# A change to a kernel

A Trainium2 kernel in Tile. Each change is traced through the code before it is run; then its result is given, and at the end why.

## The inputs

From the reference program:

~~~python
D_MODEL = 1024
BATCH = 1
SEQ = 1024
DEPTH = 1
D_MIX = D_MODEL
POOL_WINDOWS = (2, 4, 8, 16)
POOL_GROUPS = len(POOL_WINDOWS)
POOL_CH = 64
POOL_WIDTH = POOL_GROUPS * POOL_CH
MAX_WIN = max(POOL_WINDOWS)
HGRN_WIDTH = D_MIX - POOL_WIDTH
HGRN_HEAD_DIM = 128
HGRN_HEADS = HGRN_WIDTH // HGRN_HEAD_DIM
CHUNK = 64
D_FF = 4 * D_MODEL
RMS_EPS = 1e-5
IN_WIDTH = POOL_WIDTH + 4 * HGRN_WIDTH
kernel_name = "hymba_pool_hgrn2_hybrid"
_drawn_inputs = setup_inputs
def setup_inputs(seed: int = 0) -> dict:
    key = jax.random.key(seed)
    ks = jax.random.split(key, 12)
    f32 = jnp.float32
    x = jax.random.normal(ks[0], (BATCH, SEQ, D_MODEL), f32)
    norm_mix_g = 1.0 + 0.05 * jax.random.normal(ks[1], (DEPTH, D_MODEL), f32)
    w_in = jax.random.normal(ks[2], (DEPTH, D_MODEL, IN_WIDTH), f32) * D_MODEL ** -0.5
    pool_w = jax.random.normal(ks[3], (DEPTH, POOL_GROUPS, POOL_CH, POOL_CH), f32) * POOL_CH ** -0.5
    pool_scale = 1.0 + 0.1 * jax.random.normal(ks[4], (DEPTH, POOL_WIDTH), f32)
    hgrn_lb_logits = 0.5 * jax.random.normal(ks[5], (DEPTH, HGRN_WIDTH), f32)
    hgrn_norm_g = 1.0 + 0.05 * jax.random.normal(ks[6], (DEPTH, HGRN_WIDTH), f32)
    w_out = jax.random.normal(ks[7], (DEPTH, D_MIX, D_MODEL), f32) * D_MIX ** -0.5
    norm_mlp_g = 1.0 + 0.05 * jax.random.normal(ks[8], (DEPTH, D_MODEL), f32)
    w_up = jax.random.normal(ks[9], (DEPTH, D_MODEL, D_FF), f32) * D_MODEL ** -0.5
    w_down = jax.random.normal(ks[10], (DEPTH, D_FF, D_MODEL), f32) * D_FF ** -0.5
    final_norm_g = 1.0 + 0.05 * jax.random.normal(ks[11], (D_MODEL,), f32)
    return {"x": x, "norm_mix_g": norm_mix_g, "w_in": w_in, "pool_w": pool_w,
            "pool_scale": pool_scale, "hgrn_lb_logits": hgrn_lb_logits,
            "hgrn_norm_g": hgrn_norm_g, "w_out": w_out, "norm_mlp_g": norm_mlp_g,
            "w_up": w_up, "w_down": w_down, "final_norm_g": final_norm_g}
def setup_inputs(seed=0):
    import zlib
    import numpy as np
    out = dict(_drawn_inputs(seed))
    spreads = {}
    factors = {}
    for name, (base, spread) in spreads.items():
        noise = np.random.default_rng([zlib.crc32(name.encode()), seed]).standard_normal(out[name].shape)
        drawn = base * np.exp(spread * noise) if base else spread * noise
        out[name] = __import__('jax').numpy.asarray(drawn.astype(out[name].dtype))
    for name, factor in factors.items():
        out[name] = (out[name] * factor).astype(out[name].dtype)
    return out
~~~

## The kernel

This version passes the check below. Parts that the changes do not touch are left out, as marked.

~~~python
from contextlib import ExitStack
import numpy as np
import concourse.bass as bass
import concourse.tile as tile
from concourse import mybir
from concourse.masks import make_identity
from concourse._compat import with_exitstack
F32 = mybir.dt.float32
F32R = mybir.dt.float32r
BF16 = mybir.dt.bfloat16
U8 = mybir.dt.uint8
AF = mybir.ActivationFunctionType
ALU = mybir.AluOpType
P = 128
S = 1024
D = 1024
NT = S // P
KT = D // P
POOL_W = 256
HW = 768
NH = 6
D_FF = 4096
EPS = 1e-5
WINDOWS = (2, 4, 8, 16)
PAD = 16
FILL = 160
STAGES = ("near", "middle", "far", "keys", "updates", "output")
LAGS = {48: (5, 14, 8, 4, 1, 9), 64: (6, 19, 10, 0, 16, 10), 96: (6, 19, 10, 0, 18, 14)}
LAGS = {steps: dict(zip(STAGES, lags)) for steps, lags in LAGS.items()}
FIRST_LAG = 9
WARM_UP = 8
MIX_ORDER = (2, 3, 4, 5, 6, 0, 1, 7)
LEVELS = (1, 2, 4, 8, 16, 32)
TRIO = 3
FIRST_ORDER = (1, 2, 5, 6, 3, 7, 4)
ORDER = (1, 5, 6, 3, 7, 2, 4)
DOWN_ORDER = (1, 5, 3, 6, 7, 2, 4)
UP_GROUPS = D_FF // (4 * P)
DOWN_GROUPS = UP_GROUPS // 2
def storage_tile(chunk):
    return chunk // 2 + chunk % 2 * (NT // 2)
def storage_rows():
    order = np.empty((NT, P), np.int64)
    for c in range(NT):
        chunk = np.arange(c * P, (c + 1) * P)
        order[storage_tile(c)] = chunk[::-1] if c % 2 else chunk
    return order.reshape(S)
@with_exitstack
# ... lines 49 to 67 left out
):
    nc = tc.nc
    pe, act, dve, pool = nc.tensor, nc.scalar, nc.vector, nc.gpsimd
    const = ctx.enter_context(tc.tile_pool(name="const", bufs=1))
    small = ctx.enter_context(tc.tile_pool(name="small", bufs=4))
    filler = ctx.enter_context(tc.tile_pool(name="filler", bufs=1))
    filler.tile([P, FILL], U8, name="filler")
    big = ctx.enter_context(tc.tile_pool(name="big", bufs=4))
    psd = tc.alloc_tile_pool(name="psd", bufs=3, space=bass.MemoryType.PSUM)
    pss = tc.alloc_tile_pool(name="pss", bufs=2, space=bass.MemoryType.PSUM)
    psm = tc.alloc_tile_pool(name="psm", bufs=3, space=bass.MemoryType.PSUM)
    dram = ctx.enter_context(tc.tile_pool(name="dram", bufs=1, space=bass.MemoryType.DRAM))
    def spill(shape, name):
        return dram.tile(shape, F32, name=name, tag=name)
    def dense_ps(name):
        return psd.tile([P, 512], F32, tag="dense", name=name)
    def score_ps(name):
        return pss.tile([P, 512], F32, tag="score", name=name)
    def misc_ps(name):
        return psm.tile([P, 512], F32, tag="misc", name=name)
    ident = const.tile([P, P], F32, name="ident")
    make_identity(nc, ident)
    nhalf = const.tile([P, NT], F32, name="nhalf")
    pool.memset(nhalf, -0.5)
    junk = const.tile([P, 512], BF16, name="junk")
    def bcast_row(row, name):
        t = const.tile([P, D], F32, tag="gb", name=name)
        nc.sync.dma_start(t, row.partition_broadcast(P))
        return t
    def split(hi, lo, src):
        act.copy(hi, src)
        dve.tensor_tensor(out=lo, in0=src, in1=hi.bitcast(F32), op=ALU.subtract)
    def mm3(ps, lhs, rhs, start, stop, goes_on=False):
        (lh, ll), (rh, rl) = lhs, rhs
        pe.matmul(ps, lh, rh, start=start, stop=False, skip_group_check=goes_on)
        pe.matmul(ps, lh, rl, start=False, stop=False, skip_group_check=goes_on)
        pe.matmul(ps, ll, rh, start=False, stop=stop, skip_group_check=goes_on)
    def rstd_of(ss, n, width, small, name):
        ms = small.tile([P, n], F32, tag="ms", name=f"ms_{name}")
        dve.tensor_scalar(ms, ss, 1.0 / width, EPS, op0=ALU.mult, op1=ALU.add)
        r = small.tile([P, n], F32, tag="rstd", name=f"rstd_{name}")
        pool.tensor_tensor(out=r, in0=ms, in1=nhalf[:, :n], op=ALU.pow)
        return r
    def transposed(src, hi, lo, col, name):
        for b in range(2):
            pt = misc_ps(f"pt_{name}_{b}")
            for j in range(4):
                pe.transpose(pt[:, j * P:(j + 1) * P], src[:, (4 * b + j) * P:(4 * b + j + 1) * P], ident)
            pv = pt.rearrange("p (j t) -> p j t", j=4)
            split(hi[:, 4 * b:4 * b + 4, col:col + P], lo[:, 4 * b:4 * b + 4, col:col + P], pv)
    B = 32
    def blocks_turned(dst, src):
        dve.transpose(dst, src.rearrange("p n (b i) -> p b n i", i=B))
    def blocks_moved(dst, src, name):
        n = src.shape[2] * B
        t = spill([P, 4 * n], name)
        nc.sync.dma_start(t, src.rearrange("p b n i -> p (b n i)"))
        tv = t.rearrange("(a j) (b x) -> b j a x", a=4, b=4)
        for b in range(4):
            nc.sync.dma_start(dst[b * B:(b + 1) * B], tv[b])
    def big_pair(name):
        return [
            tuple(big.tile([P, KT, 512], F32R, tag="big", name=f"{name}_{part}{h}") for part in ("hi", "lo"))
            for h in range(2)
        ]
    wring = {"raw": [], "split": [], "n": 0}
    wring["split"] += [ctx.enter_context(tc.tile_pool(name="wsplit", bufs=4))]
    wraw = tc.alloc_tile_pool(name="wraw", bufs=2)
    wring["raw"] += [wraw]
    def load_w(src, shape, name, queue=nc.sync, raw=None, parts=split):
        n = wring["n"]
        wring["n"] += 1
        if raw is None:
            raw = wring["raw"][n % len(wring["raw"])].tile([P, *shape], F32, tag="raw", name=f"raw_{name}")
        queue.dma_start(raw, src)
        pool_ = wring["split"][n % len(wring["split"])]
        hi = pool_.tile([P, *shape], F32R, tag="whi", name=f"whi_{name}")
        lo = pool_.tile([P, *shape], F32R, tag="wlo", name=f"wlo_{name}")
        parts(hi, lo, raw)
        return hi, lo
    w_in_v = w_in[0].rearrange("(j p) c -> p j c", p=P)
    w_up_v = w_up[0].rearrange("(j p) c -> p j c", p=P)
    mixp = tc.alloc_tile_pool(name="mixp", bufs=2, side="right")
    def mix_tile(n, name):
        return mixp.tile([P, S], F32, tag="mix" if n < NH - 2 else "late", name=name, bufs=NH - 2 if n < NH - 2 else 2)
    mix = [None] * KT
    with ExitStack() as pa:
        cmix = pa.enter_context(tc.tile_pool(name="cmix", bufs=1))
        dmask = cmix.tile([P, 32], U8, name="dmask")
        lmask = cmix.tile([P, (len(LEVELS) - 1) * 2, 16], U8, name="lmask")
        ones = cmix.tile([P, 32], F32, name="ones")
        pconst = cmix.tile([P, 2, PAD + 1], F32, name="pconst")
        g1 = cmix.tile([P, KT], F32, name="g1")
        pscale = cmix.tile([P, 2], F32, name="pscale")
        hg = cmix.tile([P, NH], F32, name="hg")
        lbl = cmix.tile([P, NH], F32, name="lbl")
        lb = cmix.tile([P, NH], F32, name="lb")
        om = cmix.tile([P, NH], F32, name="om")
        pw = cmix.tile([P, 2, 64], F32, name="pw")
        pws = [cmix.tile([P, 2, P], F32R, name=f"pw_{part}") for part in ("hi", "lo")]
        ha = pa.enter_context(tc.tile_pool(name="ha", bufs=2))
        HALF = S // 2
        V0 = POOL_W + 2 * HW
        def strided(t, offset, dims):
            ap = t[:, :] if len(t.shape) == 2 else t.rearrange("p a b -> p (a b)")
            return bass.AP(ap.tensor, ap.offset + offset, [ap.ap[0], *[list(d) for d in dims]])
        def queries(t, m):
            return strided(t, m, [(HALF - m, 2), (2 * m, HALF // (2 * m)), (1, m)])
        def keys(t, m):
            return strided(t, 0, [(HALF + m, 2), (2 * m, HALF // (2 * m)), (1, m)])
        def sibling(t, of_keys, m):
            n = HALF // m
            off, step = (1, n - 1) if of_keys else (0, n + 1)
            return strided(t, off, [(step, 2), (2, n // 2), (0, m)])
        VC = TRIO * P
        def v_weights(trio):
            c0 = V0 + trio * VC
            return [load_w(w_in_v[:, 2 * b:2 * b + 2, c0:c0 + VC], [2, VC], f"v{trio}_{b}") for b in range(KT // 2)]
        warm = small.tile([P, 1], F32, tag="ss", name="warm")
# ... lines 187 to 192 left out
        def load_rows(i):
            t = mix_tile(i % NH, f"xn_{i}")
            nc.sync.dma_start(t, x[0, i * P:(i + 1) * P, :])
            return t
        scores = ha.tile([P, NT, P], F32, name="scores", tag="scores", bufs=1)
        within = ha.tile([P, NT, 32], F32, name="within", tag="within", bufs=1)
        hT = big_pair("hT")
        vts = {}
# ... lines 201 to 204 left out
        rms_col = const.tile([P, NT], F32, name="rms_col")
        rms_row = const.tile([P, S], F32, tag="gb", name="rms_row")
        def xt_hi(h, j):
            act.activation(hT[h][0][:, j, :], xts[h, j], AF.Copy, scale=g1[:, j:j + 1])
        def xt_lo(h, j):
            dve.scalar_tensor_tensor(
                out=hT[h][1][:, j, :], in0=xts[h, j], scalar=g1[:, j:j + 1], in1=hT[h][0][:, j, :].bitcast(F32),
                op0=ALU.mult, op1=ALU.subtract,
            )
        def load_xt(h, tags):
            for j in range(KT):
                if j % 2 == 0:
                    t = ha.tile([P, 2, HALF], F32, tag=tags[j // 2][0], name=f"xt_{h}_{j // 2}", bufs=tags[j // 2][1])
                nc.sync.dma_start(t[:, j % 2, :], x_t_v[:, j, h * HALF:(h + 1) * HALF])
                xts[h, j] = t[:, j % 2, :]
                yield j
        def first_V(h, ws, place):
            banks = [(score_ps if i == 3 else place)(f"ps_v0_{h}_{i}") for i in range(4)]
            for j in range(KT):
                (wh, wl), b = ws[j // 2], j % 2
                for parts in (((0, wh), (0, wl)), ((1, wh),)):
                    for i in range(4):
                        for part, w in parts:
                            pe.matmul(
                                banks[i][:, :VC], hT[h][part][:, j, i * P:(i + 1) * P], w[:, b, :],
                                start=j == 0 and part == 0 and w is wh, stop=j == KT - 1 and part == 1,
                            )
                yield
            return banks
        def row_scales(h, tiles):
            ss = small.tile([P, 4], F32, tag="sso", name=f"ssx_{h}")
            for i, t in enumerate(tiles):
                squares = ha.tile([P, D], BF16, tag="pair", name=f"squares_{h}_{i}", bufs=3)
                act.activation(squares, t, AF.Square, accum_out=ss[:, i:i + 1])
                yield
            ms = small.tile([P, 4], F32, tag="ms", name=f"msx_{h}")
# ... lines 241 to 243 left out
            rb = ha.tile([P, 4, P], F32, tag="pair", name=f"rb_{h}", bufs=3)
            dve.tensor_copy(rb, r[:, :, None].to_broadcast([P, 4, P]))
            yield
            pt = score_ps(f"pt_rms_{h}")
# ... lines 248 to 250 left out
        def finish(work):
            while True:
                try:
                    next(work)
                except StopIteration as end:
                    return end.value
        def values(trio):
            for hd in range(TRIO * trio, TRIO * (trio + 1)):
                vts[hd] = ha.tile([P, NT, P], F32, tag="V", name=f"V_{hd}", bufs=4)
# ... lines 260 to 273 left out
        def scaled_V(trio, ps, i):
            for n in range(TRIO):
                act.activation(
                    vts[TRIO * trio + n][:, i, :], ps[:, n * P:(n + 1) * P], AF.Copy, scale=rms_col[:, i:i + 1]
                )
        def col_tile(c0, name, raw=None, parts=split):
            return load_w(w_in_v[:, :, c0:c0 + P], [KT, P], name, raw=raw, parts=parts)
        def dense_T(dst, w, h, name):
            ps = dense_ps(f"ps_{name}_{h}")
            for j in range(KT):
                mm3(ps, (w[0][:, j, :], w[1][:, j, :]), (hT[h][0][:, j, :], hT[h][1][:, j, :]), j == 0, j == KT - 1)
                yield
            rv, pv = rms_row[:, h * HALF:(h + 1) * HALF], ps
            if len(dst.shape) == 3:
                rv, pv = rv.rearrange("p (c t) -> p c t", t=P), pv.rearrange("p (c t) -> p c t", t=P)
            dve.tensor_tensor(out=dst, in0=pv, in1=rv, op=ALU.mult)
            return ps
        def gated(t, w, h, name, weights=None):
            sl = t[:, h * HALF:(h + 1) * HALF]
            ps = yield from dense_T(sl, w, h, name)
            act.activation(ps, sl, AF.Sigmoid)
            if weights is None:
                dve.tensor_tensor(out=sl, in0=ps, in1=sl, op=ALU.mult)
            else:
                dve.scalar_tensor_tensor(out=sl, in0=ps, scalar=weights, in1=sl, op0=ALU.mult, op1=ALU.mult)
        def forget(f, k, w, h, hd):
            f, k = (t[:, h * HALF:(h + 1) * HALF] for t in (f, k))
            yield from dense_T(k, w, h, f"f{hd}")
            act.activation(f, k, AF.Sigmoid)
            act.activation(k, k, AF.Sigmoid, scale=-1.0)
            act.mul(k, k, om[:, hd:hd + 1])
            pool.tensor_scalar(f, f, om[:, hd:hd + 1], lb[:, hd:hd + 1], op0=ALU.mult, op1=ALU.add)
        def head_tiles(hd):
            return [ha.tile([P, S], F32, tag=tag, name=f"{tag}_{hd}", bufs=1 if tag == "F" else 2) for tag in "QFK"]
        def gate_input(hd):
            return ha.tile([P, S], F32, tag="G", name=f"g_{hd}", bufs=1)
        def q_weights(hd, raw=None, parts=split):
            return col_tile(POOL_W + hd * P, f"q_{hd}", raw, parts)
        def f_weights(hd, raw=None, parts=split):
            return col_tile(POOL_W + HW + hd * P, f"f{hd}", raw, parts)
        def early_raw(tag, name):
            return ha.tile([P, KT, P], F32, tag=tag, name=f"raw_{name}", bufs=1)
        def column_sums(ps, terms, cols):
            for g in range(4):
                pe.matmul(ps[g * 32:(g + 1) * 32, cols], ones, terms[:, :, g, :], start=True, stop=True)
        def hgrn(hd, q, f, k, vt):
            sc = scores
            d0 = ha.tile([P, S], F32, tag="pair", name=f"d0_{hd}", bufs=3)
            dve.tensor_tensor(out=d0, in0=q, in1=k, op=ALU.mult)
            dve.tensor_tensor(out=q, in0=q, in1=f, op=ALU.mult)
            d1 = ha.tile([P, HALF], F32, tag="pair", name=f"d1_{hd}", bufs=3)
# ... lines 325 to 327 left out
            dec = ha.tile([P, S], F32, tag="T", name=f"dec_{hd}", bufs=1)
            t_m, off = deepen(q, k, f, dec, 0, 1)
            def pairs_of(m):
                kq = ha.tile([P, 2, HALF], F32, tag="pair", name=f"kq_{hd}_{m}", bufs=3)
                ks, qs = kq[:, 0, :], kq[:, 1, :].rearrange("p (a j x) -> p a j x", a=2, x=P // 2)
                act.copy(qs.rearrange("p a j (n m) -> p a (j n) m", m=m), queries(q, m))
                act.copy(strided(ks, 0, [(m, 2), (2 * m, HALF // (2 * m)), (1, m)]), keys(k, m))
                return ks, qs
            def products_of(m, ks, qs, ps, off):
                w = max(32, 2 * m)
                for c in range(NT // 2):
                    for g in range(P // w):
                        pe.matmul(
                            strided(ps[g * w:(g + 1) * w], off + c * w // 2, [(2 * w, 2), (1, w // 2)]),
                            ks[:, c * P + g * w:c * P + (g + 1) * w], qs[:, :, c, g * w // 2:(g + 1) * w // 2],
                            start=True, stop=True,
                        )
            def take(m, ps, off):
                dve.copy_predicated(
                    strided(within, m, [(P - m, 2), (32, NT // 2), (2 * m, 16 // m), (1, m)]),
                    strided(lmask, 32 * LEVELS.index(m), [(16, 2), (0, NT // 2), (m, 16 // m), (1, m)]),
                    ps[:, off:off + 128].rearrange("p (a j n m) -> p a j n m", a=2, j=NT // 2, m=m),
                )
            ps = score_ps(f"sc_{hd}_near")
# ... lines 352 to 356 left out
            dve.copy_predicated(
                within, dmask[:, None, :].to_broadcast([P, NT, 32]), ps[:, :256].rearrange("p (c x) -> p c x", x=32)
            )
            take(1, ps, 256)
            take(2, ps, 384)
            kqs = []
            for m in (4, 8, 16):
                t_m, off = deepen(q, k, t_m, dec, off, m // 2)
                kqs.append(pairs_of(m))
            yield "middle"
            ps = score_ps(f"sc_{hd}_middle")
            for n, m in enumerate((4, 8, 16)):
# ... lines 369 to 371 left out
            for g in range(4):
                pr = slice(g * 32, (g + 1) * 32)
                act.copy(sc[pr, :, pr], within[pr])
            t_m, off = deepen(q, k, t_m, dec, off, 16)
            kq = pairs_of(32)
            t_m, off = deepen(q, k, t_m, dec, off, 32)
            yield "far"
            ps = score_ps(f"sc_{hd}_32")
            products_of(32, *kq, ps, 0)
# ... lines 381 to 390 left out
                pe.matmul(
                    ps[a:a + 64, i * 64:(i + 1) * 64], k[:, i * P + a:i * P + a + 64],
                    q[:, i * P + 64 - a:i * P + P - a], start=True, stop=True,
                )
            act.copy(sc[:64, :4, 64:], ps[:64, :256].rearrange("p (c t) -> p c t", c=4))
            act.copy(sc[64:, 4:, :64], ps[64:, 256:].rearrange("p (c t) -> p c t", c=4))
            t_m, off = deepen(q, k, t_m, dec, off, 64)
            kn = ha.tile([P, NT, P], F32, tag="Kn", name=f"kn_{hd}", bufs=1)
            st = ha.tile([P, NT, P], F32, tag="S", name=f"st_{hd}", bufs=1)
            yield "keys"
            by_blocks = hd in (TRIO - 1, TRIO)
            if by_blocks:
                turned = ha.tile([P, 4, NT - 1, B], F32, tag="pair", name=f"turned_k_{hd}", bufs=3)
                blocks_turned(turned, k[:, :(NT - 1) * P].rearrange("p (c t) -> p c t", t=P))
                kb = kn.rearrange("p c t -> p (c t)")[:, :(NT - 1) * P].rearrange("p (a x) -> p a x", a=4)
                blocks_moved(kb, turned, f"k_{hd}")
            for b in range(0 if by_blocks else 2):
                pt = misc_ps(f"ptk_{hd}_{b}")
                for c in range(4 - b):
# ... lines 410 to 414 left out
            for b in range(2):
                pu = misc_ps(f"pu_{hd}_{b}")
                for c in range(4 - b):
                    i = 4 * b + c
                    cs = slice(c * P, (c + 1) * P)
                    if not by_blocks:
                        pe.matmul(pu[:, cs], kn[:, i, :], vt[:, i, :], start=True, stop=True)
                        continue
# ... lines 423 to 425 left out
            for c in range(NT - 1):
                i, nxt = storage_tile(c), storage_tile(c + 1)
                u = pus[i // 4][:, (i % 4) * P:(i % 4 + 1) * P]
                if c == 0:
                    dve.tensor_copy(st[:, nxt, :], u)
                else:
                    dve.scalar_tensor_tensor(
                        out=st[:, nxt, :], in0=st[:, i, :], scalar=t_m[:, i:i + 1], in1=u, op0=ALU.mult, op1=ALU.add,
                    )
            yield "output"
            on = ha.tile([P, NT, P], F32, tag="Kn", name=f"on_{hd}", bufs=1)
            for b in range(2):
# ... lines 438 to 443 left out
                ss = small.tile([P, 4], F32, tag="sso", name=f"sso_{hd}_{b}")
                for c in range(4):
                    act.activation(junk[:, :P], po[:, c * P:(c + 1) * P], AF.Square, accum_out=ss[:, c:c + 1])
                r = rstd_of(ss, 4, P, small, f"o_{hd}_{b}")
                dve.tensor_tensor(
                    out=on[:, 4 * b:4 * b + 4, :], in0=po.rearrange("p (c t) -> p c t", c=4),
                    in1=r[:, :, None].to_broadcast([P, 4, P]), op=ALU.mult,
                )
            if hd == NH - 1:
                return on
            turned = ha.tile([P, 4, NT, B], F32, tag="S", name=f"turned_{hd}", bufs=1)
            blocks_turned(turned, on)
            ont = ha.tile([P, 4, NT * B], F32, tag="Kn", name=f"onT_{hd}", bufs=1)
            blocks_moved(ont, turned, f"on_{hd}")
            return ont
        def deepen(q, k, t_m, dec, off, m):
            n = S // (2 * m)
            dve.tensor_tensor(out=queries(q, m), in0=queries(q, m), in1=sibling(t_m, False, m), op=ALU.mult)
            dve.tensor_tensor(out=keys(k, m), in0=keys(k, m), in1=sibling(t_m, True, m), op=ALU.mult)
            tv = t_m.rearrange("p (n two) -> p n two", two=2)
            nxt = dec[:, off:off + n]
            dve.tensor_tensor(out=nxt, in0=tv[:, :, 0], in1=tv[:, :, 1], op=ALU.mult)
            return nxt, off + n
        def mixed(hd, on, gate, place=misc_ps):
            t = mix_tile(hd, f"mix_{2 + hd}")
            mix[2 + hd] = t
            if hd < NH - 1:
                by_quarter = "p (c a i) -> p a c i"
                dve.tensor_tensor(
                    out=t.rearrange(by_quarter, a=4, i=B), in0=on.rearrange("p a (c i) -> p a c i", i=B),
                    in1=gate.rearrange(by_quarter, a=4, i=B), op=ALU.mult,
                )
                return
            for b in range(2):
                pt = place(f"pto_{hd}_{b}")
                for c in range(4):
                    pe.transpose(pt[:, c * P:(c + 1) * P], on[:, 4 * b + c, :], ident)
                sl = slice(b * 512, (b + 1) * 512)
                dve.tensor_tensor(out=t[:, sl], in0=pt, in1=gate[:, sl], op=ALU.mult)
        def by_chunk(ap, h):
            v = ap.rearrange("p (c two t) -> p c two t", two=2, t=P)[:, :, h, :]
            return v[:, :, ::-1] if h else v
        def pool_input(kt, wins):
            u = ha.tile([P, S], F32, tag="GQ"[kt], name=f"u_{kt}", bufs=1 + kt)
            w = col_tile(kt * P, f"pool{kt}")
            ready_w["g"] = gate_weights(NH - 2 + kt)
            for h in range(2):
                yield from dense_T(by_chunk(u, h), w, h, f"pool{kt}")
# ... lines 492 to 506 left out
            parts = [wring["split"][0].tile([P, S], F32R, tag=f"w{part}", name=f"w{part}_win_{kt}") for part in ("hi", "lo")]
# ... lines 508 to 511 left out
        def pool_output(kt, u):
            t = ha.tile([P, S], F32, tag="V", name=f"mix_{kt}", bufs=4)
            for b in range(2):
                ps = score_ps(f"psp_{kt}_{b}")
                mm3(ps, [w[:, kt, :] for w in pws], [part[:, b * 512:(b + 1) * 512] for part in u], True, True)
                for h in range(2):
                    c0 = h * 512 + b * 256
                    act.mul(
                        t[:, c0:c0 + 256].rearrange("p (c t) -> p c t", t=P), by_chunk(ps, h), pscale[:, kt:kt + 1]
                    )
            mix[kt] = t
        def gate_weights(hd):
            return col_tile(POOL_W + 3 * HW + hd * P, f"g_{hd}")
        def gate(hd):
            gates[hd] = g = gate_input(hd)
            wg = ready_w.pop("g", None) or gate_weights(hd)
            for h in range(2):
                yield from gated(g, wg, h, f"g_{hd}", hg[:, hd:hd + 1])
        def beside(hd):
            if hd == TRIO:
                yield from gate(hd - 1)
            if hd + 1 < NH:
                heads[hd + 1] = q, f, k = head_tiles(hd + 1)
                wq = ready_w.pop("q", None) or q_weights(hd + 1)
                for h in range(2):
                    yield from gated(q, wq, h, f"q_{hd + 1}")
                wf = ready_w.pop("f", None) or f_weights(hd + 1)
                for h in range(2):
                    yield from forget(f, k, wf, h, hd + 1)
            if hd == TRIO - 1:
                yield from dense_V(1)
            elif hd + 2 < NH:
                yield from gate(hd)
            elif hd + 1 < NH:
                pooled[0] = yield from pool_input(0, [mix_tile(NH - 1, f"win{n}_0") for n in range(2)])
            else:
                wins = [ha.tile([P, S], F32, tag=tag, name=f"win{tag}_1", bufs=n) for tag, n in (("K", 2), ("F", 1))]
                yield from gate(hd - 1)
                pool_output(0, pooled[0])
                pooled[1] = yield from pool_input(1, wins)
                work = gate(hd)
                for _ in range(KT + KT // 2):
                    yield next(work)
                pool_output(1, pooled[1])
                yield from work
        heads, gates, pooled, ready_w, xts, w0 = {}, {}, {}, {}, {}, []
        def steps(work, n=KT):
            for _ in range(n):
                next(work)
        later = []
        def put_off(*split_of):
            later.append(split_of)
        with tc.manual_schedule(engines={mybir.EngineType.PE, mybir.EngineType.DVE, mybir.EngineType.Activation}):
            for j in load_xt(0, (("Q", 2), ("Q", 2), ("K", 2), ("K", 2))):
                xt_hi(0, j)
                if j % 2 == 0:
                    raw = wraw.tile([P, 2, VC], F32, tag="raw", name=f"raw_v0_{j // 2}")
                    w0.append([wring["split"][0].tile([P, 2, VC], F32R, tag=f"w{part}", name=f"w{part}_v0_{j // 2}") for part in ("hi", "lo")])
                n = 1 if j < 2 else 2 if j % 2 == 0 else 0
                if n:
                    ks = slice(j % 2, j % 2 + n)
# ... lines 573 to 586 left out
            mx = small.tile([P, NH], F32, tag="lbt", name="lb_shift")
            dve.tensor_tensor(out=mx, in0=lbl, in1=lbl, op=ALU.subtract)
            ex = small.tile([P, NH], F32, tag="lbt", name="lb_exp")
            act.activation(ex, mx, AF.Exp)
            rc = small.tile([P, NH], F32, tag="lbt", name="lb_rcp")
            dve.reciprocal(rc, ex)
            sm = small.tile([P, NH], F32, tag="lbt", name="lb_soft")
            dve.tensor_tensor(out=sm, in0=ex, in1=rc, op=ALU.mult)
            dve.tensor_tensor(out=lb, in0=sm, in1=sm, op=ALU.subtract)
            dve.tensor_scalar(om, lb, -1.0, 1.0, op0=ALU.mult, op1=ALU.add)
            heads[0] = q, f, k = head_tiles(0)
            values(0)
            scales = [row_scales(h, xns[4 * h:4 * h + 4]) for h in range(2)]
            steps(scales[0], 5)
            split(*later.pop(0))
            for i, ps in enumerate(vps):
                scaled_V(0, ps, i)
            vps = finish(first_V(1, w0, misc_ps))
            split(*later.pop(0))
            steps(scales[1], 5)
            finish(scales[0])
            for i, ps in enumerate(vps):
                scaled_V(0, ps, 4 + i)
            pool.memset(ones, 1.0)
            mraw = ha.tile([P, len(LEVELS) * 2 + 1, 32], mybir.dt.int32, tag="Kn", name="mraw", bufs=1)
# ... lines 612 to 626 left out
            for n in range(2):
                for e in range(2):
                    nc.sync.dma_start(pw[e * 64:(e + 1) * 64, n, :], pool_w[0, 2 * n + e])
            chain = hgrn(0, *heads[0], vts[0])
            stage = next(chain)
        for e in range(2):
            pr = slice(e * 64, (e + 1) * 64)
            split(*(w[pr, :, pr] for w in pws), pw[pr])
        with tc.manual_schedule(engines={mybir.EngineType.PE}):
            for hd in range(NH):
                work = beside(hd)
                lags = LAGS[{TRIO - 1: 96, TRIO: 64}.get(hd, 48)]
                if hd:
                    chain = hgrn(hd, *heads[hd], vts[hd])
                    stage = next(chain)
                while stage:
                    for _ in range(lags[stage] + (FIRST_LAG if hd == 0 and stage == "near" else 0)):
                        next(work, None)
                    if stage == "middle" and hd:
                        mixed(hd - 1, on, gates[hd - 1])
                    try:
                        stage = next(chain)
                    except StopIteration as end:
                        on, stage = end.value, None
                finish(work)
        def row_block(src, r0, n, c0, name):
            return load_w(src[r0 * P:(r0 + n) * P, c0:c0 + 512].rearrange("(j p) c -> p j c", p=P), [n, 512], name)
        ws = [None] * (KT // 2)
        mT = big_pair("mT")
        def mix_split(h, j):
            split(mT[h][0][:, j, :], mT[h][1][:, j, :], mix[j][:, h * 512:(h + 1) * 512])
        def first_operands(js):
            for j in js:
                if ws[j // 2] is None:
                    ws[j // 2] = row_block(w_out[0], j // 2 * 2, 2, 0, f"wo_0_{j // 2}")
                mix_split(0, j)
        for pool_ in (psm, pss, psd):
            pool_.release()
        psb = ctx.enter_context(tc.tile_pool(name="psb", bufs=8, space=bass.MemoryType.PSUM, reuse_waits="tile"))
        def bank(name):
            return psb.tile([P, 512], F32, tag="bank", name=name)
        def products_out(banks, weight, js):
            for j in js:
                for i, ps in banks.items():
                    m, c = mT[i // 4], i % 4 * P
                    mm3(ps, (m[0][:, j, c:c + P], m[1][:, j, c:c + P]), weight(j), j == MIX_ORDER[0], j == MIX_ORDER[-1])
        def left_weight(j):
            hi, lo = ws[j // 2]
            return hi[:, j % 2, :], lo[:, j % 2, :]
        with tc.manual_schedule(engines={mybir.EngineType.PE}):
# ... lines 677 to 679 left out
            with tc.manual_schedule(engines={mybir.EngineType.DVE, mybir.EngineType.Activation}):
                first_operands(MIX_ORDER[3:-1])
                mixed(NH - 1, on, gates[NH - 1], bank)
                first_operands(MIX_ORDER[-1:])
                products_out(first_rows, left_weight, MIX_ORDER[3:])
# ... lines 685 to 687 left out
    big2 = ctx.enter_context(tc.tile_pool(name="big2", bufs=3, side="right", reuse_waits="tile"))
    def pair_of(pool_, name):
        t = pool_.tile([P, 2, 4, 512], F32R, tag="big", name=name)
        return t[:, 0], t[:, 1]
    def sub(out_, a, b):
        dve.tensor_tensor(out=out_, in0=a, in1=b, op=ALU.subtract)
    def add(out_, a, b):
        dve.tensor_tensor(out=out_, in0=a, in1=b, op=ALU.add)
    ctx.enter_context(tc.manual_schedule(engines={mybir.EngineType.PE}))
    x_mid = [spill([P, D], f"x_mid{i}") for i in range(NT)]
    rawp = tc.alloc_tile_pool(name="rawp", bufs=2, reuse_waits="tile")
    sums = tc.alloc_tile_pool(name="sums", bufs=2, reuse_waits="tile")
    quadp = tc.alloc_tile_pool(name="quadp", bufs=4, reuse_waits="tile")
    with ExitStack() as pb:
        g2 = bcast_row(norm_mlp_g, "g2")
        xs = {}
        for n, (pool_, tag) in enumerate(((rawp, "raw"), (rawp, "raw"), (sums, "sum"), (sums, "sum"))):
            t = pool_.tile([P, 2, 512], F32, tag=tag, name=f"xl_{n}")
            xs[2 * n, 0], xs[2 * n + 1, 0] = t[:, 0], t[:, 1]
        wo1 = [pair_of(big2, f"wo_1_{b}") for b in range(2)]
        for b in range(2):
            raw = quadp.tile([P, 4, 512], F32, tag="quad", name=f"raw_wo_1_{b}")
# ... lines 710 to 715 left out
        def right_weight(j):
            hi, lo = wo1[j // 4]
            return hi[:, j % 4, :], lo[:, j % 4, :]
        def rstd_of_parts(parts, name):
            for n, ss in enumerate(parts):
                t = small.tile([P, 1], F32, tag="part", name=f"ms{n}_{name}", bufs=8)
                if n == 0:
                    dve.tensor_scalar(t, ss, 1.0 / D, EPS, op0=ALU.mult, op1=ALU.add)
                else:
                    dve.scalar_tensor_tensor(out=t, in0=ss, scalar=1.0 / D, in1=ms, op0=ALU.mult, op1=ALU.add)
                ms = t
            r = small.tile([P, 1], F32, tag="rstd", name=f"rstd_{name}")
            pool.tensor_tensor(out=r, in0=ms, in1=nhalf[:, :1], op=ALU.pow)
            return r
        quad = {k: quadp.tile([P, 4, 512], F32, tag="quad", name=f"quad_{k[0]}{k[1]}") for k in ((0, 1), (1, 0), (0, 0), (1, 1))}
        sss = [small.tile([P, 2], F32, tag="ss2", name=f"ss2_{i}", bufs=8) for i in range(NT)]
        def rows_out(i, dh, ps):
            xh, cs = xs[i, dh], slice(dh * 512, (dh + 1) * 512)
            add(xh, ps, xh)
            act.activation(junk, xh, AF.Square, accum_out=sss[i][:, dh:dh + 1])
            nc.gpsimd.dma_start(x_mid[i][:, cs], xh)
        def rows_normed(i):
            r = rstd_of_parts([sss[i][:, e:e + 1] for e in range(2)], f"n2_{i}")
            for dh in range(2):
                cs = slice(dh * 512, (dh + 1) * 512)
                dve.scalar_tensor_tensor(out=hns[i][:, cs], in0=xs[i, dh], scalar=r, in1=g2[:, cs], op0=ALU.mult, op1=ALU.mult)
        def mlp_input(i):
            for dh in range(2):
                pt = bank(f"pt_h2_{i}_{dh}")
                for j in range(4):
                    pe.transpose(pt[:, j * P:(j + 1) * P], hns[i][:, (4 * dh + j) * P:(4 * dh + j + 1) * P], ident)
                c = i % 4 * P
                act.copy(quad[dh, i // 4][:, :, c:c + P], pt.rearrange("p (j t) -> p j t", j=4))
        h2 = {}
        def operand(n, pool_, src):
            h2[n] = pair_of(pool_, f"h2op_{n}")
            split(*h2[n], src)
        def hi_part(hi, lo, src):
            act.copy(hi, src)
        def lo_part(hi, lo, src):
            dve.tensor_tensor(out=lo, in0=src, in1=hi.bitcast(F32), op=ALU.subtract)
        def mixed_blocks(i, between=lambda: None):
            b11, b12, b21, b22 = (quad[k][:, :, i % 4 * P:(i % 4 + 1) * P] for k in ((0, 0), (0, 1), (1, 0), (1, 1)))
            sub(b11, b12, b11)
            part = *(t[:, :, i % 4 * P:(i % 4 + 1) * P] for t in h2[5]), b11
            hi_part(*part)
            between()
            lo_part(*part)
            sub(b11, b22, b11)
            sub(b12, b22, b12)
            sub(b21, b21, b11)
        def product_out(i, dh):
            ps = bank(f"ps_o_{dh}_{i}")
            products_out({i: ps}, right_weight if dh else left_weight, MIX_ORDER)
            rows_out(i, dh, ps)
        for i, ps in first_rows.items():
            rows_out(i, 0, ps)
        for i in range(2, NT):
            product_out(i, 0)
        his = [wring["split"][0].tile([P, D], F32, tag="whi", name=f"hn_{n}") for n in range(2)]
        los = [wring["split"][0].tile([P, 2, 512], F32, tag="wlo", name=f"xr_{n}") for n in range(2)]
# ... lines 777 to 792 left out
        def up_raw(g, fh, dk, rawp):
            t = rawp.tile([P, 4, 256], F32, tag="raw", name=f"raw_wu_{g}_{fh}{dk}")
            c0 = (2 * g + fh) * 256
            nc.sync.dma_start(t, w_up_v[:, 4 * dk:4 * dk + 4, c0:c0 + 256])
            return t
        def up_sum(g, n, w, s):
            if n == 5:
                s[0] = sums.tile([P, 4, 256], F32, tag="sum", name=f"wsum_{g}")
                add(s[0], w[1, 0], w[1, 1])
            elif n == 6:
                sub(s[0], s[0], w[0, 0])
            elif n == 3:
                sub(s[0], w[0, 1], s[0])
            elif n == 7:
                s[1] = sums.tile([P, 4, 256], F32, tag="sum", name=f"wdif_{g}")
                sub(s[1], w[0, 0], w[1, 0])
            return {1: w[0, 0], 2: w[0, 1], 3: s.get(0), 4: w.get((1, 1)), 5: s.get(0), 6: s.get(0), 7: s.get(1)}[n]
        def up_split(g, n):
            pool_ = wring["split"][0]
            return tuple(pool_.tile([P, 4, 256], F32R, tag=f"w{part}", name=f"w{part}_wu_{g}_{n}") for part in ("hi", "lo"))
        def up_weights(g, n, w, s):
            src = up_sum(g, n, w, s)
            hi, lo = up_split(g, n)
            split(hi, lo, src)
            return hi, lo
        def up_product(n, weights, ps, fresh):
            hi, lo = weights
            for e in range(2):
                fc = slice(e * P, (e + 1) * P)
                for k in range(4):
                    mm3(
                        ps[e], (hi[:, k, fc], lo[:, k, fc]), (h2[n][0][:, k, :], h2[n][1][:, k, :]),
                        fresh and k == 0, k == 3, not fresh,
                    )
                yield e
        def up_banks(g, key):
            return [bank(f"ps_u{key}_{g}_{e}") for e in range(2)]
# ... lines 830 to 835 left out
        def first_operand(n):
            pool_, src = places_first[n]
            h2[n] = pair_of(pool_, f"h2op_{n}")
            return *h2[n], src
        def first_weights(n):
            src = up_sum(0, n, w_first, s_first)
            split_first[n] = up_split(0, n)
            return *split_first[n], src
# ... lines 844 to 846 left out
        for _ in up_product(1, split_first[1], first["a"], True):
# ... lines 848 to 859 left out
        for _ in up_product(2, split_first[2], first["b"], True):
            pass
        def up_group(g, order):
# ... lines 863 to 869 left out
            def quarter(name):
                place = {"h11": 0, "h22": 0, "h12": 1, "hs3": 1, "hs2": 2, "h21": 3, "hs4": 3}[name]
                if place not in pairs:
                    pairs[place] = [quadp.tile([P, 2, 2, 512], F32, tag="quad", name=f"hid_{g}_{place}"), 0]
                t, n = pairs[place]
                pairs[place][1] += 1
                return t[:, n]
            def relu2(t):
                dve.scalar_tensor_tensor(out=t, in0=t, scalar=0.0, in1=t, op0=ALU.max, op1=ALU.mult)
            def keep(n, t):
                nc.gpsimd.dma_start(store[n][:, at, :], t)
# ... lines 881 to 893 left out
            def drain(n):
                for e in range(2):
                    sums_out(n, e, banks[bank_of[n]][e])
            def run(n):
                key = bank_of[n]
                fresh = key not in banks
                if fresh:
                    banks[key] = up_banks(g, key)
                weights = ready[n] if n in ready else up_weights(g, n, w, s)
                return up_product(n, weights, banks[key], fresh)
# ... lines 904 to 955 left out
    with ExitStack() as pd:
        hraw = pd.enter_context(tc.tile_pool(name="hraw", bufs=3, reuse_waits="tile"))
        big3 = pd.enter_context(tc.tile_pool(name="big3", bufs=2, reuse_waits="tile"))
# ... lines 959 to 961 left out
        def squares(i, cs):
            ss = small.tile([P, 1], F32, tag="ss3", name=f"ss3_{i}_{cs.start}", bufs=16)
            act.activation(junk[:, :cs.stop - cs.start], xs[i][:, cs], AF.Square, accum_out=ss)
            return ss
        def right_half(i, y):
            ss = small.tile([P, 1], F32, tag="part", name=f"ss_{i}", bufs=8)
            dve.tensor_scalar(ss, squares(i, slice(512, D)), 1.0 / D, EPS, op0=ALU.mult, op1=ALU.add)
            sss[i] = ss
            ys[i] = y
            dve.tensor_tensor(out=y[:, 512:], in0=xs[i][:, 512:], in1=gf[:, 512:], op=ALU.mult)
        def row_scale(i, ss):
            ms = small.tile([P, 1], F32, tag="ms", name=f"ms_n3_{i}")
            dve.tensor_scalar(ms, ss, 1.0 / D, sss[i], op0=ALU.mult, op1=ALU.add)
            r = small.tile([P, 1], F32, tag="rstd", name=f"rstd_n3_{i}")
            pool.tensor_tensor(out=r, in0=ms, in1=nhalf[:, :1], op=ALU.pow)
            return r
        def left_rows(i, r):
            dve.scalar_tensor_tensor(out=ys[i][:, :512], in0=xs[i][:, :512], scalar=r, in1=gf[:, :512], op0=ALU.mult, op1=ALU.mult)
            nc.sync.dma_start(out[0, i * P:(i + 1) * P, :512], ys[i][:, :512])
        def last_rows(i, r):
            y, n = ys[i], 704
            dve.tensor_scalar(y[:, :n], y[:, :n], r, None, op0=ALU.mult)
            nc.sync.dma_start(out[0, i * P:(i + 1) * P, :n], y[:, :n])
            act.mul(y[:, n:], y[:, n:], r)
            act.dma_start(out[0, i * P:(i + 1) * P, n:], y[:, n:])
        def weighted(i, cs):
            dve.tensor_tensor(out=ys[i][:, cs], in0=xs[i][:, cs], in1=gf[:, cs], op=ALU.mult)
        def right_rows(i, r):
            act.mul(ys[i][:, 512:], ys[i][:, 512:], r)
            act.dma_start(out[0, i * P:(i + 1) * P, 512:], ys[i][:, 512:])
        def load_group(g):
            w, held = [], []
            for h in range(2):
                pool_ = big3 if g else places.pop(0)
                held.append(pool_)
                t = pool_.tile([P, 4, D], F32, tag="big", name=f"raw_wd_{g}_{h}")
                for e in range(2):
                    nc.sync.dma_start(t[:, 2 * e:2 * e + 2, :], w_down_v[:, 2 * g + e, h])
                w.append(t)
            return w, held
        def weights(w, n):
            w11, w12, w21, w22 = (t[:, :, s * 512:(s + 1) * 512] for t in w for s in range(2))
            if n == 5:
                sub(w11, w12, w11)
            elif n == 6:
                sub(w12, w22, w12)
                sub(w22, w22, w11)
            elif n == 4:
                sub(w21, w21, w22)
            return {1: w11, 2: w21, 3: w22, 4: w21, 5: w11, 6: w22, 7: w12}[n]
        def operands(g, n):
            if n == DOWN_ORDER[0]:
                groups[g] = load_group(g)
                if g == 0:
                    for i in range(NT):
                        xs[i] = wring["split"][0].tile([P, D], F32, tag=("whi", "wlo")[i % 2], name=f"x_{i}")
                        nc.sync.dma_start(xs[i], x_mid[i])
            raw = hraw.tile([P, 4, 512], F32, tag="hraw", name=f"hraw_{g}_{n}")
# ... lines 1020 to 1053 left out
        for at, (g, n) in enumerate(products[:-2]):
# ... lines 1055 to 1057 left out
            if last and n == 6:
                rows = [groups[g][0][0], places.pop(0).tile([P, 4, D], F32, tag="big", name="y")]
# ... lines 1060 to 1065 left out
        with tc.manual_schedule(engines={mybir.EngineType.DVE, mybir.EngineType.Activation, mybir.EngineType.Pool}):
# ... lines 1067 to 1069 left out
            for (g, n), (pools, a, b) in zip(products[-2:], ((pools, a, b), ahead)):
                for i, cs in product(g, n, a, b):
                    if cs.stop == 256:
# ... lines 1073 to 1075 left out
                        both = small.tile([P, 1], F32, tag="part", name=f"ss_{i}_left", bufs=8)
# ... lines 1077 to 1079 left out
                    if cs.start == 256:
                        ss = small.tile([P, 1], F32, tag="ss3", name=f"ss3_{i}_last", bufs=16)
# ... lines 1082 to 1095 left out
_INS = [
# ... lines 1097 to 1099 left out
_BY_COLUMN = ["norm_mix_g", "pool_scale", "hgrn_lb_logits", "hgrn_norm_g"]
_OUTS = [((1, S, D), "float32")]
# ... lines 1102 to 1115 left out
def kernel(**inputs):
# ... lines 1117 to 1129 left out
    for name, a in {**given, **_constants()}.items():
        arrays[f"in_{name}_dram"] = a
        args.append(nc.dram_tensor(f"in_{name}_dram", a.shape, _mybir.dt.from_np(a.dtype), kind="ExternalInput").ap())
    for i, (shape, dtype) in enumerate(_OUTS):
        dt = _mybir.dt.from_np(np.dtype(dtype))
        args.append(nc.dram_tensor(f"out_{i}_dram", shape, dt, kind="ExternalOutput").ap())
# ... lines 1136 to 1140 left out
~~~

## The check

Each version is built for the chip and then run in the instruction-level simulator with its race detector on. The run must end, and the outputs must be finite and agree with the reference within bounds. A version can fail by a data race, a semaphore race, a deadlock, NaN or inf, wrong values, a read of memory that it has not written, or a refusal by the build. The simulator fills memory that was never written with NaN and refuses most reads of bytes that still belong to an earlier tile. Tile gives a tile its slot at its first write; tiles of one tag take their slots in the order in which the code first writes them, while other ready work may be reordered; a deadlock over slots is found when the kernel is built.

## Change 1, to the kernel above

~~~diff
--- before.py
+++ after.py
@@ -25,8 +25,12 @@
 PAD = 16
 FILL = 160
 STAGES = ("near", "middle", "far", "keys", "updates", "output")
-LAGS = {48: (5, 14, 8, 4, 1, 9), 64: (6, 19, 10, 0, 16, 10), 96: (6, 19, 10, 0, 18, 14)}
-LAGS = {steps: dict(zip(STAGES, lags)) for steps, lags in LAGS.items()}
+LAGS = (
+    (5, 14, 8, 4, 1, 9), (0, 14, 8, 0, 16, 9), (0, 19, 10, 0, 18, 14), (0, 12, 10, 0, 20, 17), (0, 11, 8, 0, 16, 10),
+    (0, 11, 8, 4, 1, 9),
+)
+LAGS = [dict(zip(STAGES, lags)) for lags in LAGS]
+TURNED_KEYS = range(1, NH - 1)
 FIRST_LAG = 9
 WARM_UP = 8
 MIX_ORDER = (2, 3, 4, 5, 6, 0, 1, 7)
@@ -394,11 +398,12 @@
                 )
             act.copy(sc[:64, :4, 64:], ps[:64, :256].rearrange("p (c t) -> p c t", c=4))
             act.copy(sc[64:, 4:, :64], ps[64:, 256:].rearrange("p (c t) -> p c t", c=4))
-            t_m, off = deepen(q, k, t_m, dec, off, 64)
+            chunks = small.tile([P, NT], F32, tag="chunks", name=f"chunks_{hd}", bufs=2)
+            t_m, _ = deepen(q, k, t_m, chunks, 0, 64)
             kn = ha.tile([P, NT, P], F32, tag="Kn", name=f"kn_{hd}", bufs=1)
             st = ha.tile([P, NT, P], F32, tag="S", name=f"st_{hd}", bufs=1)
             yield "keys"
-            by_blocks = hd in (TRIO - 1, TRIO)
+            by_blocks = hd in TURNED_KEYS
             if by_blocks:
                 turned = ha.tile([P, 4, NT - 1, B], F32, tag="pair", name=f"turned_k_{hd}", bufs=3)
                 blocks_turned(turned, k[:, :(NT - 1) * P].rearrange("p (c t) -> p c t", t=P))
@@ -635,19 +640,21 @@
         with tc.manual_schedule(engines={mybir.EngineType.PE}):
             for hd in range(NH):
                 work = beside(hd)
-                lags = LAGS[{TRIO - 1: 96, TRIO: 64}.get(hd, 48)]
-                if hd:
-                    chain = hgrn(hd, *heads[hd], vts[hd])
-                    stage = next(chain)
+                lags, then = LAGS[hd], None
                 while stage:
                     for _ in range(lags[stage] + (FIRST_LAG if hd == 0 and stage == "near" else 0)):
                         next(work, None)
                     if stage == "middle" and hd:
                         mixed(hd - 1, on, gates[hd - 1])
+                    if stage == "output" and hd + 1 < NH:
+                        then = hgrn(hd + 1, *heads[hd + 1], vts[hd + 1])
+                        next(then)
                     try:
                         stage = next(chain)
                     except StopIteration as end:
                         on, stage = end.value, None
+                chain = then
+                stage = next(chain) if chain else None
                 finish(work)
         def row_block(src, r0, n, c0, name):
             return load_w(src[r0 * P:(r0 + n) * P, c0:c0 + 512].rearrange("(j p) c -> p j c", p=P), [n, 512], name)
~~~

### Trace

1. The hunks, in diff order.
 - `LAGS` becomes a list of one six-entry row per head, indexed by `hd`, and `TURNED_KEYS = range(1, NH - 1)` is new. They touch only how many `next(work)` calls run before each stage.
 - The last `deepen(…, 64)` writes `chunks`, a new [P, 8] F32 tile in pool `small` (tag "chunks", bufs 2), in place of the tail of `dec` (tag "T", bufs 1).
 - `by_blocks` now holds for heads 1 to 4 instead of 2 and 3. It touches tags "pair" and "Kn" and DRAM tiles `k_1` and `k_4`.
 - The driver loop creates `hgrn(hd + 1)` and advances it once at stage "output" of head `hd`. It advances it once more after head `hd` ends. This moves first uses of "pair" and "T", and reads of `heads[hd + 1]`.

2. `chunks`. `n = S // (2 * 64)` is 8, so `dec[:, 0:8]` fits the [P, 8] tile exactly. `t_m[:, i:i + 1]` is read for `i = storage_tile(c)`, c = 0..6, giving 0, 4, 1, 5, 2, 6, 3, all inside 8. The multiplication reads `tv[:, :, 0]` and `tv[:, :, 1]` of the 16-wide level. The write `out=nxt` covers all 8 columns before the update loop reads them. Growth is 32 bytes per slot before padding. Two slots cover head hd and head hd + 1. This closes.

3. Tag "T". Does the early `dec_{hd+1}` clash with `dec_hd`? The last read of `dec_hd` is now inside `deepen(…, 64)`, before `yield "keys"`. The new `dec` is first written after the update loop has been emitted. The slot is free by then, and the new holder waits only on earlier DVE work. This closes.

4. Tag "pair", bufs 3. On the printed lines, the early part of `hgrn(hd + 1)` takes `d0` and `d1`. Between that call and the end of head `hd`, the printed output stage allocates `on` (Kn), `turned` (S) and `ont` (Kn), none of them "pair". The last "pair" user of head `hd` is `turned_k_{hd}`, whose reader is the spill DMA in `blocks_moved`. No cycle appears in the printed lines.

5. `by_blocks` for heads 1 and 4. `blocks_turned` is a DVE transpose of F32 from SBUF to SBUF in 32×32 blocks, which is what the Trainium skill says of the VectorE transpose path. Seven chunks give `src.shape[2] * B` = 7·32 = 224, a DRAM tile [P, 896], and `kb` is [P, 4, 224]. The DRAM names `k_1` and `k_4` are distinct from `k_2` and `k_3`. The product lines for this branch (423 to 425) are left out; the printed condition sends all four heads there alike. This closes as far as printed.

6. Are `heads[hd + 1]` fully written when `next(then)` emits `d0 = q * k`? In `dense_T` there is one `yield` per j, eight per half. Each `gated` or `forget` writes its result only on the `next` after its eighth yield. Q and F for two halves need 32 yields, so the 33rd `next` finishes them. For hd = 3, `gate(2)` comes first with 16 yields, so the 49th finishes them. The `next` totals at the output check are:
 - hd 0: 5+14+8+4+1+9+9 = 50.
 - hd 1: 47 with the near entry 0.
 - hd 2: 19+10+0+18+14 = 61.
 - hd 3: 12+10+0+20+17 = 59, against 49.
 - hd 4: 11+8+0+16+10 = 45.

 All suffice. `vts[3]` is needed at hd 2. `dense_V(1)` starts on call 33 and 61 calls are made; its body is left out, so where it calls `values(1)` is not seen.

7. Which stage does head hd ≥ 1 start in? The first `next(then)` stops at the first yield and its value is dropped. The second gives `stage`. With "near" as the only yield before `yield "middle"`, the stage begins at "middle". If a further yield were hidden, its lag would be the "near" entry, which is 0 for heads 1 to 5. Either way, the count of `next(work)` calls before the "middle" test equals `lags["middle"]`.

8. What does that test call? `if stage == "middle" and hd: mixed(hd - 1, on, gates[hd - 1])`. `mixed` for hd - 1 < 5 multiplies `on` by the whole of `gate.rearrange("p (c a i) -> p a c i", …)`, that is all S = 1024 columns. So both halves of `gates[hd - 1]` must have been written by then. Who writes them, per head?
 - hd 1: `gate(0)` runs inside `beside(0)`, drained by `finish(work)`.
 - hd 2: `gate(1)` runs inside `beside(1)`, also drained.
 - hd 4: `gate(3)` runs at the end of `beside(3)`, drained.
 - hd 3: `beside(2)` takes the branch `hd == TRIO - 1`, so it runs `dense_V(1)` and no gate. `gate(2)` is the first thing in `beside(3)`, by `if hd == TRIO: yield from gate(hd - 1)`.
 - hd 5: `beside(4)` runs `pool_input`; `gate(4)` runs inside `beside(5)`.

9. hd = 3 by hand. `work = beside(3)` is fresh. `LAGS[3]` is (0, 12, 10, 0, 20, 17).
 - Call 1 executes `gates[2] = g = gate_input(2)`, emits j = 0 of half 0 and yields. Calls 2 to 8 emit j = 1..7.
 - Call 9 writes `sl` = columns 0:512 through the `rms_row` multiply, the sigmoid and the final product. It then emits j = 0 of half 1.
 - Calls 10 to 12 emit j = 1..3 of half 1.
 - `mixed(2, on, gates[2])` is then emitted.

 Half 1's first write, `dve.tensor_tensor(out=dst, in0=pv, in1=rv, …)`, is emitted on call 17. At call 12, columns 512:1024 of `g_2` have no writer in program order.

10. Does the old row disagree with this count? The old row for hd 3 was (6, 19, …), so 25 calls preceded `mixed(2)`, and 25 ≥ 17. For hd 5 the old row gave 5+14 = 19 ≥ 17. The new values are 12 and 11, both below 17. The old counts clear the threshold and the new ones do not.

11. Could ordering still save the read? Tile derives dependencies from the order of the trace. A read emitted before a write makes the write wait for the read, so `mixed(2)` is not held for half 1's product. The G slot has bufs 1. `g_2` takes it with its half 0 write, and columns 512:1024 still carry the bytes of `g_1`, the previous G holder. The multiply reads those bytes on every schedule, since the later write must follow it.

12. Does it block instead? Half 1's matmuls need a dense bank and weights, neither of which depends on `mixed(2)`. Half 1's DVE write merely follows `mixed(2)`. `mixed(2)` needs `on`, half 0 of the gate and a mix slot. No wait cycle arises from these lines.

13. hd = 5 repeats the fault. `LAGS[5]` gives 11 calls before `mixed(4)`. `beside(5)` starts with `gate(4)`, so half 1 is again unwritten. The previous holder of G there is `u_0`, from `pool_input` with tag `"GQ"[0]`. This is reached only after head 3.

14. Weighing. The early start of the next head, the `chunks` tile and the wider `by_blocks` close on the printed lines. The shortened lags do not: the read of columns 512:1024 of `g_2` at head 3 precedes any write of them under that tile, on every schedule. If the values alone were compared they would also be wrong, but the simulator refuses the stale bytes at the read itself. The forecast is a read of memory still holding an earlier tile's data, met in `mixed(2)`.

Verdict before the run: it reads memory that it has not written, or goes out of bounds (chance of passing: 4 in 100).

### Result

The version read memory that it had not written, or went out of bounds.

~~~text
RuntimeError: Attempt to read data for sbuf tensor g_2_2228 (id: 211) accessed memory that's potentially conflicting with
  - g_1_1394 (line 313, id: 145)
~~~

## Trying a fix

Steps 9 and 11 found it: `g_2_2228` (id 211) is read while `g_1_1394` (id 145, line 313) holds columns 512:1024. `LAGS` set it off. `mixed` needs 17 calls first; testing "far" gives head 3 22, head 5 19, sparing both rows.

~~~diff
--- before.py
+++ after.py
@@ -645,5 +645,5 @@
                     for _ in range(lags[stage] + (FIRST_LAG if hd == 0 and stage == "near" else 0)):
                         next(work, None)
-                    if stage == "middle" and hd:
+                    if stage == "far" and hd:
                         mixed(hd - 1, on, gates[hd - 1])
                     if stage == "output" and hd + 1 < NH:
~~~

Half 1 of `gates[2]` and `gates[4]` is now emitted on call 17, before the read. The later read still precedes the next G writer (call 41 at heads 1 and 4) and `kn`, which takes the Kn slot in stage "keys". The build already placed every tile; holding G and Kn slightly longer closes no printed cycle. A fault later in the simulated run, hidden by this one, is the remaining risk. Chance of passing: 84 in 100.

The patched version passed the check.

The run confirms that moving `mixed` to "far" cures the fault; the patched version was not run on a chip. It gives up the earlier place of `mixed` also at heads 1, 2 and 4, whose gates were already complete, so G and Kn slots are held through one more stage. The same line mends head 5, which no run tested alone. The hidden later fault that the forecast feared did not show.

## Why change 1 failed

Tile orders a read only behind writes issued before it, so the consumer has to be emitted after the producer's last write to the bytes it reads. Only in the iterations of heads 3 and 5 is the gate that `mixed(hd - 1)` reads written by that iteration's own `beside(hd)`; the old loop also spent the "near" entry there, so the old rows put 6 + 19 = 25 and 5 + 14 = 19 calls before the read.

By the code a chip would be harmed: half of `mix_4` would be multiplied by head 1's gate. This was not run.

The trace in hindsight. Steps 9 and 11 decided it.

Step 4 is false where it says "The last "pair" user of head `hd` is `turned_k_{hd}`": heads 0 and 5 are outside `TURNED_KEYS` and have no such tile; the last printed one of head 0 is `kq_0_32`. The conclusion of no cycle does not change. Step 1 is false where it says of `LAGS` and `TURNED_KEYS` that "They touch only how many `next(work)` calls run before each stage": `TURNED_KEYS` sets `by_blocks`, as its own third bullet shows, and changes no count. Step 2 is false where it has `t_m[:, i:i + 1]` read for c = 0: there the loop only copies `u`, so the columns read are 4, 1, 5, 2, 6, 3, still all inside 8.

Steps 5 and 6 rested partly on left-out lines (the by-blocks products, `dense_V`); the patched version keeps those changes and passes, which settles them for the simulator.

The second fault, that of step 13 at head 5, is absent from the patched version: 11 + 8 = 19 calls, at least 17.

To carry over. When a change alters how many generator steps precede a consumer, count the steps until the producer's last write to the bytes that the consumer reads, for every loop index, especially where a branch delays one head's producer into the next iteration.
